# A change to a kernel

A Trainium2 kernel in raw Bass. Each change is traced through the code before it is run; then its result is given, and at the end why.

## The inputs

From the reference program:

~~~python
D_MODEL = 1024
BATCH = 1
SEQ = 256
DEPTH = 2
N_MIXERS = 3
N_HEADS = 8
HEAD_DIM = D_MODEL // N_HEADS
ROT_DIM = HEAD_DIM // 4
ROPE_THETA = 500000.0
MOBA_BLOCK = 256
MOBA_TOPK = 3
Q_CHUNK = 16
POOL_WINDOWS = (2, 4, 8, 16)
N_POOL_GROUPS = len(POOL_WINDOWS)
POOL_GROUP_DIM = D_MODEL // N_POOL_GROUPS
CONV_WIDTH = 3
D_FF = 4 * D_MODEL
NORM_EPS = 1e-6
NEG_INF = -1e30
CHUNK = 64
N_A_LAYERS = DEPTH // 2
N_B_LAYERS = DEPTH - N_A_LAYERS
MLA_HEADS = 8
Q_LORA = 384
KV_LORA = 256
NOPE_DIM = 128
ROPE_DIM = 64
V_DIM = 128
ROPE_THETA_2 = 10000.0
Q_BLOCK = 128
B_HEADS = 16
B_HEAD_DIM = 64
LEFT_CHUNKS = 8
BAND = (LEFT_CHUNKS + 1) * CHUNK
MAX_REL = 256
REL_TABLE = MAX_REL + CHUNK
D_FF_2 = -(-8 * D_MODEL // (3 * 256)) * 256
EPS = 1e-6
_drawn_inputs = setup_inputs
def setup_inputs(seed=0):
    out = dict(first_inputs(seed))
    for name, value in second_inputs(seed + 1).items():
        if name != "x":
            out[name + "_2"] = value
    return out
def setup_inputs(seed=0):
    import zlib
    import numpy as np
    out = dict(_drawn_inputs(seed))
    spreads = {}
    factors = {'norm_mix': 4.478, 'mla_g_q_2': 4.225, 'b_rel_table_2': 3.767}
    for name, (base, spread) in spreads.items():
        noise = np.random.default_rng([zlib.crc32(name.encode()), seed]).standard_normal(out[name].shape)
        drawn = base * np.exp(spread * noise) if base else spread * noise
        out[name] = __import__('jax').numpy.asarray(drawn.astype(out[name].dtype))
    for name, factor in factors.items():
        out[name] = (out[name] * factor).astype(out[name].dtype)
    return out
~~~

## The kernel

This version passes the check below. Parts that the changes do not touch are left out, as marked.

~~~python
from contextlib import ExitStack
import concourse.bass as bass
from concourse import mybir
F32 = mybir.dt.float32
F32R = mybir.dt.float32r
I32 = mybir.dt.int32
ALU = mybir.AluOpType
ACT = mybir.ActivationFunctionType
P = 128
T = 256
TT = T // P
D = 1024
# ... lines 13 to 16 left out
SLOTS = 4
# ... lines 18 to 40 left out
def plan():
    def add(kind, n, width=W):
        first = len(CHUNKS)
        CHUNKS.extend((kind, i, width) for i in range(n))
        return first
    def mlp(layer):
        first = len(CHUNKS)
# ... lines 48 to 54 left out
        first = len(CHUNKS)
# ... lines 56 to 79 left out
AT = plan()
# ... lines 81 to 83 left out
def place():
    ffn = {AT["ffn0"] + m for m in range(2, 3 * NF)} | {AT["ffn1"] + m for m in range(2, 3 * NF)}
    slot, prev, nth = [], [], []
    last = [-SLOTS + s for s in range(SLOTS)]
# ... lines 88 to 93 left out
        last[s] = c
# ... lines 95 to 106 left out
def two_blocks(nc, a, out):
    with ExitStack() as ctx:
# ... lines 109 to 168 left out
        ps = ctx.enter_context(nc.psum_tensor("ps", [P, 8 * HALF], F32))
        def bank(b, lo=0, hi=HALF):
# ... lines 171 to 174 left out
        w_used = sem("w_used")
# ... lines 176 to 191 left out
        x_ready = sem("x_ready")
# ... lines 193 to 199 left out
        acc_part = sem("acc_part")
# ... lines 201 to 225 left out
        v_copied = sem("v_copied")
        kT_copied = sem("kT_copied")
        vs_copied = sem("vs_copied")
# ... lines 229 to 252 left out
        mlp = [Ffn("mlp0", AT["mlp0"]), Ffn("mlp1", AT["mlp1"])]
        ffn = [Ffn("ffn0", AT["ffn0"]), Ffn("ffn1", AT["ffn1"])]
        moba = Attn("moba", 8, 128.0 ** -0.5, 0)
        mla = Attn("mla", 8, 192.0 ** -0.5, 16)
        chk = Attn("chk", 16, 1.0, 32)
        mla.by_row = q_scale
        XR = {"mix0": 0, "mlp0": 1, "mix1": 2, "mlp1": 3, "final": 4, "pre0": 5, "fpre0": 6,
              "kvsrc": 7, "pre1": 7, "fpre1": 8}
        TURN = {"mix0": 0, "mlp0": 1, "mlp1": 2, "pre0": 3, "lora": 4, "fpre0": 5, "kvsrc": 6,
                "pre1": 7, "fpre1": 8}
        XSR = {"mix0": 0, "mlp0": 1, "mix1": 2, "mlp1": 3, "pre0": 4, "lora": 5, "fpre0": 6,
               "kvsrc": 7, "pre1": 8, "fpre1": 9}
        ACTN = {"mix0": 0, "mlp0": 1, "mix1": 2, "mlp1": 3, "pre0": 4, "lora": 5, "fpre0": 6,
                "kvsrc": 7, "pre1": 8, "fpre1": 9}
        ACC = {"wo": 0, "mlp0": 1, "mlp1": 2, "mwo": 3, "ffn0": 4, "bwo": 5, "ffn1": 6}
# ... lines 268 to 274 stand in the diff
        POSTS = {"post0": "fpre0", "fpost0": "kvsrc", "post1": "fpre1"}
        GATE, UP = 6, 4
        def turned_bank(name, p):
            return 4 + (p % 2 if name in SPLIT_ENTRY else p)
        def quarter(name, p):
            h, t = (p % 2, p // 2) if name in BY_TILES else (p // 2, p % 2)
            return h, t, slice(h * HALF, (h + 1) * HALF)
        def act_quarter(acts, name, p):
            h, t, _ = quarter(name, p)
            return acts[:, 4 * h:4 * h + 4, t * P:(t + 1) * P]
# ... lines 285 to 294 left out
        LORA_PARTS = ((0, 0, 3), (1, 0, 3), (0, 3, 6), (1, 3, 6))
# ... lines 296 to 306 left out
        def source(kind, i):
# ... lines 308 to 313 left out
            if kind == "wa":
# ... lines 315 to 348 left out
        def row(name, lo=0, hi=D):
# ... lines 350 to 356 left out
        def _(sp):
# ... lines 358 to 416 left out
            for t in range(TT):
                for h in range(2):
                    sp.wait_ge(x_ready, 4 * 9 + 2 * t + h + 1)
# ... lines 420 to 422 left out
        BOTH = "both token tiles"
        def norm_stat(name, t, what, lo=0, hi=1):
# ... lines 425 to 432 left out
        def _(pool):
# ... lines 434 to 471 left out
            wait_row(pool, "kvsrc")
# ... lines 473 to 485 left out
        def split_stats(act, sum_squares, root, name, done, acc):
            for t in range(TT):
                for h in range(2):
                    p = 2 * t + h
                    act.wait_ge(*((acc_part, 3 * acc + p + 1) if p < 3 else (w_used, done)))
# ... lines 491 to 495 left out
        def post_stats(act, sum_squares, root, name, done, acc):
            act.wait_ge(acc_part, 3 * acc + 2)
# ... lines 498 to 515 left out
        def _(act):
# ... lines 517 to 527 left out
            def hi_before(c):
                while cursor[0] < NCH and PREV[cursor[0]] < c:
                    hi_next()
# ... lines 531 to 554 left out
            def root(name, t, width=1):
                count = 2 if t is BOTH else 1
                act.wait_ge(var_ready, 2 * NORM[name] + (2 if t is BOTH else t + 1))
                nc.scalar.activation(norm_stat(name, t, 2, 0, width), norm_stat(name, t, 1, 0, width),
                                     ACT.Sqrt).then_inc(root_ready, count)
            def stats(name, rooted=True):
                for t in range(TT):
                    act.wait_ge(x_ready, x_done(name, t))
# ... lines 563 to 567 left out
            def copy_turned(name, parts=range(4)):
                for p in parts:
                    act.wait_ge(turned, 4 * TURN[name] + p + 1)
                    nc.scalar.activation(act_quarter(act_hi, name, p),
                                         bank(turned_bank(name, p)).rearrange("p (k t) -> p k t", t=P),
                                         ACT.Copy).then_inc(act_hi_ready, 1)
# ... lines 574 to 715 left out
            def copy_qkv(i):
                n = QKV_ORDER[i]
                hi_before(2 * i + 1)
# ... lines 719 to 727 left out
            hi_before(10)
# ... lines 729 to 732 left out
            attention(moba, AT["wo"], last_values)
            hi_before(AT["wo"] + 2)
            copy_turned("mlp0")
            stats("mlp0")
            mlp_layer(mlp[0], 0)
            hi_before(mlp[0].first + 31)
            for t in range(TT):
                for h in range(2):
                    p = 2 * t + h
                    act.wait_ge(x_ready, 4 * XR["mix1"] + p + 1)
                    if t:
                        act.wait_ge(squares, squares_before("mix1") + p - 1)
                    sum_squares("mix1", t, x[:, t, h * HALF:(h + 1) * HALF], HALF, h)
                root("mix1", t)
                if t == 0:
                    act.wait_ge(scale_ready, 4)
                    nc.scalar.activation(band[:, :, 0:T], const_band[:, :, 0:T], ACT.Copy,
                                         scale=norm_stat("mix1", 0, 6)).then_inc(band_first, 1)
# ... lines 751 to 753 left out
            hi_before(AT["pool"])
            copy_turned("mlp1")
            stats("mlp1")
            mlp_layer(mlp[1], 1)
            hi_before(mlp[1].first + 31)
            copy_turned("pre0", (0, 1))
# ... lines 760 to 765 stand in the diff
                sum_squares("pre0", t, x[:, t, :], D)
# ... lines 767 to 772 stand in the diff
                sum_squares("lora", t, lora_acc(t, 0, QL), QL, 0)
                sum_squares("lora", t, lora_acc(t, QL, QL + KVL), KVL, 1)
            def copy_lora(p):
                t, k0, k1 = LORA_PARTS[p]
                act.wait_ge(turned, 4 * TURN["lora"] + p + 1)
                n = min(k1, 5) - k0
                b = LORA_BANKS[p]
                nc.scalar.activation(act_hi[:, k0:k0 + n, t * P:(t + 1) * P],
# ... lines 781 to 794 left out
                    nc.scalar.activation(kT[:, 4 * j + 2 * b:4 * j + 2 * b + 2, :].rearrange("p h t -> p (h t)"),
                                         bank((2, 0)[j] + b), ACT.Copy).then_inc(kn_copied, 1)
            def copy_values(j):
                act.wait_ge(w_used, AT["ukv"] + j + 1)
# ... lines 799 to 824 stand in the diff
                    copy_keys(1)
                if h == 3:
                    copy_values(1)
            attention(mla, AT["mwo"], last_heads)
            hi_before(AT["mwo"] + 2)
            split_stats(act, sum_squares, root, "post0", AT["mwo"] + 4, ACC["mwo"])
            ffn_layer(ffn[0], "fpre0", "post0")
            hi_before(ffn[0].first + 32)
            split_stats(act, sum_squares, root, "fpost0", ffn[0].first + 33, ACC["ffn0"])
# ... lines 834 to 837 left out
            copy_turned("kvsrc", (0,))
            root("fpost0", 1)
            copy_turned("kvsrc", (1,))
            hi_before(AT["kvk"])
            copy_turned("kvsrc", (2, 3))
            copy_keys_rest(0)
            hi_before(AT["kvk"] + 1)
            stats("kvsrc", rooted=False)
            copy_keys_rest(1)
            root("kvsrc", BOTH)
            preload(ACT.Exp)
            hi_before(AT["kvk"] + 2)
            copy_keys_rest(2)
            hi_before(AT["kvk"] + 3)
            copy_keys_rest(3)
            act.wait_ge(diagonal_ready, 2 * SPREAD["kvsrc"] + 2)
# ... lines 854 to 863 stand in the diff
            pair_step(chk, 1)
            for j in range(2, KT + 1):
                pair_step(chk, j)
                if j < KT - 2:
                    hi_half()
            split_stats(act, sum_squares, root, "post1", AT["bwo"] + 4, ACC["bwo"])
            ffn_layer(ffn[1], "fpre1", "post1")
            post_stats(act, sum_squares, root, "fpost1", ffn[1].first + 33, ACC["ffn1"])
        @block.vector
        def _(dve):
# ... lines 874 to 883 left out
            def lo_before(c):
                while cursor[0] < NCH and PREV[cursor[0]] < c:
                    lo_next()
# ... lines 887 to 898 left out
            def lo_next():
                if half_done[0]:
                    lo_half()
                    return
                q = cursor[0]
                lo_part(SLOT[q], CHUNKS[q][2], q + 1)
                cursor[0] += 1
            def mean_square(name, t, widths=(D,), before=None):
                dve.wait_ge(squares, squares_after(name, 1 if t is BOTH else t))
                for tile in (range(TT) if t is BOTH and before else (t,)):
                    for i, w in enumerate(widths):
                        ins = nc.vector.tensor_scalar(norm_stat(name, tile, 1, i, i + 1),
                                                      norm_stat(name, tile, 0, i, i + 1),
                                                      norm_stat(before, tile, 4) if before else 1.0 / w, EPS,
                                                      ALU.mult, ALU.add)
                ins.then_inc(var_ready, 2 if t is BOTH else 1)
            def inverse_root(name, t, widths=(D,), mean=True, before=None):
# ... lines 916 to 920 left out
                dve.wait_ge(root_ready, 2 * NORM[name] + (2 if t is BOTH else t + 1))
# ... lines 922 to 936 left out
            def norm(name):
# ... lines 938 to 962 left out
            def gained(name, p):
# ... lines 964 to 967 left out
                dve.wait_ge(x_ready, 4 * XR[level] + p + 1 if name in BY_QUARTERS + BY_TILES else x_done(name, t))
# ... lines 969 to 976 left out
            def split_turned(name, parts=range(4)):
                for p in parts:
                    dve.wait_ge(act_hi_ready, 4 * ACTN[name] + p + 1)
                    nc.vector.tensor_tensor(act_quarter(act_lo, name, p),
                                            bank(turned_bank(name, p)).rearrange("p (k t) -> p k t", t=P),
                                            act_quarter(act_hi, name, p).bitcast(F32), ALU.subtract)\
                        .then_inc(act_lo_ready, 1)
# ... lines 984 to 1048 left out
            def update_x(name, t):
# ... lines 1050 to 1055 left out
                for h in range(2):
                    cols = slice(h * HALF, (h + 1) * HALF)
                    nc.vector.scalar_tensor_tensor(out=x[:, t, cols], in0=y_gained[:, t, cols],
                                                   scalar=norm_stat(name, t, 6), in1=x[:, t, cols],
                                                   op0=ALU.mult, op1=ALU.add).then_inc(x_ready, 1)
                if t == TT - 1:
                    dve.sem_inc(row_used, 2)
            def post(name, before=None, then=None):
                wait_row(dve, name)
                for t in range(TT):
# ... lines 1066 to 1068 left out
                    for h in range(2):
                        cols = slice(h * HALF, (h + 1) * HALF)
                        nc.vector.scalar_tensor_tensor(out=x[:, t, cols], in0=xs[:, t, cols],
                                                       scalar=norm_stat(name, t, 6), in1=x[:, t, cols],
                                                       op0=ALU.mult, op1=ALU.add).then_inc(x_ready, 1)
# ... lines 1074 to 1076 left out
            def sum_entry(name, waits):
                def add(p):
                    h, t, cols = quarter(name, p)
                    dve.wait_ge(*waits[p])
                    nc.vector.tensor_tensor(x[:, t, cols], x[:, t, cols], bank(2 * t + h), ALU.add)\
                        .then_inc(x_ready, 1)
# ... lines 1083 to 1153 left out
            def mlp_layer(f, between=None):
                n0, last = f.first, f is mlp[1]
# ... lines 1156 to 1238 left out
            dve.sem_inc(x_ready, 4)
# ... lines 1240 to 1311 left out
            def pool_entry():
                def st(t, k, lo=0, hi=1):
                    return norm_stat("mix1", t, k, lo, hi)
                def add(p):
                    t, h = p // 2, p % 2
                    cols = slice(h * HALF, (h + 1) * HALF)
                    dve.wait_ge(*((acc_part, 3 * ACC["mlp0"] + p + 1) if p < 3 else (w_used, mlp[0].first + 32)))
                    nc.vector.scalar_tensor_tensor(out=x[:, t, cols], in0=bank(p), scalar=norm_stat("mlp0", t, 4),
                                                   in1=x[:, t, cols], op0=ALU.mult, op1=ALU.add).then_inc(x_ready, 1)
# ... lines 1321 to 1328 left out
                def newton(t):
                    dve.wait_ge(root_ready, 2 * NORM["mix1"] + t + 1)
# ... lines 1331 to 1336 left out
                gained("mix1", 0)
                add(1)
                gained("mix1", 1)
# ... lines 1340 to 1343 left out
                gained("mix1", 2)
                variance(1)
                gained("mix1", 3)
# ... lines 1347 to 1350 left out
            mlp_layer(mlp[0], scale_pool_weights)
            pool_entry()
            lo_before(mlp[0].first + 29)
            for b in range(4):
                dve.wait_ge(act_hi_ready, 4 * ACTN["mix1"] + b + 1)
                nc.vector.tensor_tensor(act_lo[:, 2 * b:2 * b + 2, :], by_token(bank(4 + b)),
                                        act_hi[:, 2 * b:2 * b + 2, :].bitcast(F32), ALU.subtract).then_inc(act_lo_ready, 1)
            lo_before(mlp[0].first + 31)
            sum_entry("mlp1", [(pool_part, p + 1) for p in range(3)] + [(w_used, AT["pool"] + 1)])
            late_roots("mlp1", square=True)
            def both_gains():
                wait_row(dve, "final")
                wait_row(dve, "pre0")
                link(nc.vector.tensor_tensor(row("pre0"), row("pre0"), row("final"), ALU.mult))
            mlp_layer(mlp[1], both_gains)
            for p in range(4):
                h, t, cols = quarter("pre0", p)
                dve.wait_ge(*((acc_part, 3 * ACC["mlp1"] + p + 1) if p < 3 else (w_used, mlp[1].first + 32)))
# ... lines 1369 to 1386 stand in the diff
            link(nc.vector.tensor_scalar(norm_stat("final", BOTH, 4), norm_stat("final", BOTH, 4), 1.0 / D, None,
                                         ALU.mult))
# ... lines 1389 to 1395 stand in the diff
            def rope_keys(t):
                k0 = QL + KVL
                tmp = [junk[:, D - (q + 1) * ROT2:D - q * ROT2] for q in range(4)]
                rope((lora_acc(t, k0, k0 + ROT2), lora_acc(t, k0 + ROT2, k0 + 2 * ROT2)),
                     (xs[:, t, k0:k0 + ROT2], xs[:, t, k0 + ROT2:k0 + 2 * ROT2]),
                     cos[:, t, ROT1:NA], sin[:, t, ROT1:NA], ROT2, tmp).then_inc(kr_roped, 1)
            def split_lora(p):
                t, k0, k1 = LORA_PARTS[p]
                n = min(k1, 5) - k0
                dve.wait_ge(act_hi_ready, 4 * ACTN["lora"] + p + 1)
                if k1 == 6:
                    dve.wait_ge(kr_copied, t + 1)
                nc.vector.tensor_tensor(
                    act_lo[:, k0:k0 + n, t * P:(t + 1) * P],
                    bank(LORA_BANKS[p], 0, n * P).rearrange("p (k t) -> p k t", t=P),
                    act_hi[:, k0:k0 + n, t * P:(t + 1) * P].bitcast(F32), ALU.subtract)\
                    .then_inc(act_lo_ready, 1)
# ... lines 1413 to 1427 stand in the diff
            link(nc.vector.tensor_tensor(norm_stat("pre0", BOTH, 4), norm_stat("pre0", BOTH, 6),
                                         norm_stat("pre0", BOTH, 6), ALU.mult))
            dve.wait_ge(squares, squares_after("lora", 1))
# ... lines 1431 to 1435 left out
            for t in range(TT):
                ins = nc.vector.tensor_scalar(norm_stat("lora", t, 1, 0, 2), norm_stat("lora", t, 1, 0, 2),
                                              norm_stat("pre0", t, 4), EPS, ALU.mult, ALU.add)
# ... lines 1439 to 1445 left out
            for t in range(TT):
                ins = nc.vector.tensor_scalar(norm_stat("lora", t, 6, 0, 2), norm_stat("lora", t, 5, 0, 2),
                                              norm_stat("pre0", t, 6), None, ALU.mult)
            link(ins)
            k0 = QL + KVL
            dve.wait_ge(kr_roped, 2)
            for t in range(TT):
                nc.vector.tensor_scalar(xs[:, t, QL:k0], xs[:, t, QL:k0], norm_stat("lora", t, 6, 1, 2), None,
                                        ALU.mult)
                nc.vector.tensor_scalar(xs[:, t, k0 + 64:k0 + 128], xs[:, t, k0:k0 + 64], norm_stat("pre0", t, 6),
                                        None, ALU.mult)
                link(nc.vector.tensor_scalar(xs[:, t, k0:k0 + 64], xs[:, t, k0:k0 + 64], norm_stat("pre0", t, 6),
                                             None, ALU.mult))
                dve.sem_inc(xs_ready, 1)
            nc.vector.tensor_scalar(q_scale[:, 0, :], norm_stat("lora", BOTH, 6), mla.scale, None, ALU.mult)
            link(nc.vector.tensor_scalar(q_scale[:, 1, :], norm_stat("lora", BOTH, 6), -mla.scale, None, ALU.mult))
# ... lines 1462 to 1468 left out
            lo_before(AT["wa"] + 3)
# ... lines 1470 to 1476 left out
            def copy_values(j):
                dve.wait_ge(w_used, AT["ukv"] + j + 1)
                nc.vector.tensor_copy(V[:, 1, j * HALF:(j + 1) * HALF], bank((1, 3)[j])).then_inc(v_copied, 1)
            copy_values(0)
            lo_before(AT["uqr"] + 1)
            def last_heads(h):
                if h == 2:
                    lo_before(AT["uqr"] + 2)
                if h == 3:
                    copy_values(1)
                if h == mla.heads - 1:
                    for t in range(TT):
                        link(nc.vector.tensor_scalar(x[:, t, :], x[:, t, :], norm_stat("final", t, 6), None,
                                                     ALU.mult))
                if h == mla.heads + 3:
                    premix("post0")
            attention(mla, lambda h: (chunked[:, P:T], chunked), AT["mwo"], last_heads)
            lo_before(AT["mwo"] + 2)
            post_entry("post0")
            ffn_layer(ffn[0], "fpre0", "post0")
            post_entry("fpost0", "fpre0")
# ... lines 1498 to 1501 left out
            lo_before(AT["kvk"] - 2)
            update_x("fpost0", 0)
            lo_before(AT["kvk"] - 1)
# ... lines 1505 to 1507 left out
            lo_before(AT["kvk"])
            diagonals("kvsrc")
            lo_before(AT["kvk"] + 1)
            sum_keys(2)
            lo_before(AT["kvk"] + 2)
            sum_keys(3)
            copy_scales("kvsrc")
            nc.vector.tensor_scalar(query_row[:, :], scale_row[:, :], 64.0 ** -0.5, None, ALU.mult)
            dve.wait_ge(keys_summed, 4)
            for j in range(4):
                nc.vector.tensor_tensor(kT[:, 2 * j:2 * j + 2, :], kT[:, 2 * j:2 * j + 2, :], scales_2, ALU.mult)\
                    .then_inc(kT_copied, 1)
                if j == 0:
                    lo_before(AT["kvk"] + 3)
            for p in range(4):
                gained("pre1", p)
# ... lines 1524 to 1533 stand in the diff
                                        query_scales_2, ALU.mult).then_inc(qT_copied, 1)
            def biases(h):
                dve.wait_ge(bias_loaded[h % 8], 32 * (h // 8 + 1))
                return (bias[:, h % 8, P - 1::-1], bias[:, h % 8, ::-1])
            for j in range(4):
                lo_before(AT["bq"] + j)
# ... lines 1540 to 1555 left out
            ffn_layer(ffn[1], "fpre1", "post1")
            post("fpost1", "fpre1")
        @block.tensor
        def _(pe):
            def wait_chunk(value):
                pe.wait_ge(lo_ready, value)
            def product(dst, left, right, start, stop, **kw):
                nc.tensor.matmul(dst, lhsT=left[0], rhs=right[0], start=start, stop=False, **kw)
                nc.tensor.matmul(dst, lhsT=left[0], rhs=right[1], start=False, stop=False, **kw)
                return nc.tensor.matmul(dst, lhsT=left[1], rhs=right[0], start=False, stop=stop, **kw)
            def slot(c):
                s = SLOT[c]
                return (whi[:, s, :], wlo[:, s, :])
            def cols(w, lo, hi):
# ... lines 1570 to 1576 stand in the diff
                    nc.tensor.matmul(bank(b, 0, T), lhsT=ident, rhs=const[:, C_BAND:C_BAND + T],
                                     start=True, stop=True)
            def turn(name, blocks=((0, 4), (4, 8)), parts=range(4)):
                if name == "mix0":
                    pe.wait_ge(const_loaded, 16)
                    for _ in range(8):
                        nc.tensor.matmul(bank(7, 0, P), lhsT=ident, rhs=ident, start=True, stop=True)
                for p in parts:
                    h, t, _ = quarter(name, p)
                    if name in BUSY:
                        keep_busy(BUSY[name][p], 7)
                    pe.wait_ge(xs_ready, 4 * XSR[name] + p + 1)
                    k0, k1 = blocks[h]
                    for k in range(k0, k1):
                        ins = nc.tensor.transpose(bank(turned_bank(name, p), (k - k0) * P, (k - k0 + 1) * P),
                                                  xs[:, t, k * P:(k + 1) * P], ident)
                    ins.then_inc(turned, 1)
                if name in BUSY and 3 in parts:
                    keep_busy(BUSY[name][4], 0)
            def turn_lora(p):
                t, k0, k1 = LORA_PARTS[p]
                pe.wait_ge(xs_ready, 4 * XSR["lora"] + p + 1)
                for k in range(k0, k1):
                    ins = nc.tensor.transpose(bank(LORA_BANKS[p], (k - k0) * P, (k - k0 + 1) * P),
                                              xs[:, t, k * P:(k + 1) * P], ident)
                ins.then_inc(turned, 1)
            def wait_acts(name, count=4):
# ... lines 1604 to 1610 stand in the diff
                    for k in rows_of:
                        ins = product(bank(2 * t + half), left(k0 + k, t),
# ... lines 1613 to 1620 stand in the diff
                    for k in range(KT):
                        if enter and f == 0 and k % 4 == 0:
                            wait_acts(enter, 3 + k // 4 if enter in BY_TILES else 2 + 2 * (k // 4))
                        ins = product(bank(b, f * T, (f + 1) * T),
                                      cols(w, k * FC + f * P, k * FC + (f + 1) * P), acts(k),
                                      start=k == 0, stop=k == KT - 1)
                return ins
            def wide_out(w, b, enter=None):
                for f in range(2):
                    for k in range(KT):
                        if enter and f == 0 and k % 4 == 0:
                            wait_acts(enter, 3 + k // 4 if enter in BY_TILES else 2 + 2 * (k // 4))
# ... lines 1633 to 1639 left out
            def enter_by_tiles(name, w, b):
                turn(name, parts=(0, 1))
                keep_busy(BUSY_ENTRY[name], 7)
                for t in range(TT):
                    for kh in range(2):
                        wait_acts(name, 2 * t + kh + 1)
                        for f in range(2):
                            if (t, kh, f) == (0, 1, 1):
                                turn(name, parts=(2, 3))
                            main, rest = (half[:, f, t * P:(t + 1) * P] for half in wide(b))
                            both = bank(b + f).rearrange("p (a t) -> p a t", t=T)[:, :, t * P:(t + 1) * P]
                            for k in range(4 * kh, 4 * kh + 4):
# ... lines 1652 to 1663 left out
                                           rhs=probs[:, t, 0:P], start=True, stop=True)
                ins.then_inc(scale_row_made, 1)
            def head_out(first, k, final, tiles=range(TT)):
                c = first + k // 2
# ... lines 1668 to 1677 stand in the diff
                        for half in range(2):
                            ins = product(bank(2 * t + half), acts(k, t * P, (t + 1) * P),
                                          cols(slot(c), at + half * HALF, at + (half + 1) * HALF),
                                          start=k == 0, stop=False, skip_group_check=True)
                    if k % 2 and tiles[-1] == TT - 1:
# ... lines 1683 to 1691 left out
            def attention(at, score, value, w_o, final, fill):
                for h in range(at.heads + 3):
# ... lines 1694 to 1701 left out
                    if h < 4:
                        keep_busy(BUSY[at][h], 7)
# ... lines 1704 to 1744 left out
            def pairs_from(at, first, score, value, w_o, final):
                for j in range(first, KT + 1):
                    k = j - 2
                    turn_pair(at, j - 1, 0)
                    if k:
                        head_out(w_o, k - 1, final, (1,))
                    turn_pair(at, j - 1, 1)
                    pe.wait_ge(at.o_lo, k + 1)
                    head_out(w_o, k, final, (0,))
# ... lines 1754 to 1756 left out
                head_out(w_o, KT - 2, final, (1,))
                pe.wait_ge(at.o_lo, KT)
                head_out(w_o, KT - 1, final, (0,))
                head_out(w_o, KT - 1, final, (1,))
            def mlp_layer(f, norm, final):
                n0 = f.first
                def up(c, i, value, b, early=False):
                    wait_chunk(value)
                    if not early:
                        pe.wait_ge(f.summed, i - 1)
                    wide_out(slot(c), b).then_inc(w_used, 1)
                def down(c, i, value, first=False, last=False):
# ... lines 1769 to 1776 stand in the diff
                down(n0 + 2, 0, n0 + 3, first=True)
                with pe.Fori(0, (NM - 2) // 2) as n:
                    for u in range(2):
                        c = n0 + 3 + 2 * u
                        up(c, n * 2 + 2 + u, n * 4 + (c + 1), (GATE, UP)[u])
                        down(c + 1, n * 2 + 1 + u, n * 4 + (c + 2))
                down(n0 + 31, NM - 1, n0 + 32, last=True)
            def ffn_layer(f, norm):
                n0 = f.first
                def gate_up(c, i, value, first=False, spread=False):
                    wait_chunk(value)
                    if first:
                        enter_by_tiles(norm, slot(c), GATE).then_inc(w_used, 1)
                    else:
                        pe.wait_ge(f.summed, i * 2 - 1)
                        wide_out(slot(c), GATE).then_inc(w_used, 1)
                    if spread:
                        spread_scales(norm)
                    wait_chunk(value + 1)
                    if not first:
                        pe.wait_ge(f.summed, i * 2)
                    wide_out(slot(c + 1), UP).then_inc(w_used, 1)
                def down(c, i, value, first=False, last=False):
# ... lines 1800 to 1807 stand in the diff
                with pe.Fori(2, NF) as i:
                    gate_up(n0 + 5, i, i * 3 + (n0 + 6 - 6))
                    down(n0 + 7, i - 1, i * 3 + (n0 + 8 - 6))
                down(n0 + 32, NF - 1, n0 + 33, last=True)
            turn("mix0")
            def qkv_products(i, kh):
                c = 2 * i + kh
                if c == 0:
                    wait_acts("mix0", 2)
                    for h in range(2):
                        pe.wait_ge(*((lo_ready, 1) if h else (first_half_lo, 1)))
                        for t in range(TT):
                            for k in range(2 * h, 2 * h + 2):
                                ins = product(bank(t), acts(k, t * P, (t + 1) * P),
                                              cols(slot(c), k * HALF, (k + 1) * HALF), start=k == 0, stop=False)
# ... lines 1823 to 1825 left out
                if i >= 2 and kh == 0:
                    pe.wait_ge(qkv_a, i - 1)
                    pe.wait_ge(qkv_v, i - 1)
                if i == 0:
                    wait_acts("mix0", 2 * kh + 2)
                for t in range(TT):
                    for k in range(4):
                        ins = product(bank(2 * (i % 2) + t), acts(4 * kh + k, t * P, (t + 1) * P),
                                      cols(slot(c), k * HALF, (k + 1) * HALF),
                                      start=kh == 0 and k == 0, stop=kh == 1 and k == 3)
# ... lines 1836 to 1868 left out
            attention(moba,
                      lambda h, t, o: nc.tensor.matmul(o, lhsT=qT[:, h, t * P:(t + 1) * P], rhs=kT[:, h, keys(t)],
                                                       start=True, stop=True),
                      lambda h, k: V[:, k, h * HD1:(h + 1) * HD1], AT["wo"], TILES, last_values)
            mlp_layer(mlp[0], "mlp0", TILES)
            pe.wait_ge(masks_loaded, 16)
            keep_busy(5, 7)
            for t in range(TT):
                lo, hi = ((0, T), (T, 3 * P))[t]
                pe.wait_ge(xs_ready, 4 * XSR["mix1"] + 2 * t + 2)
# ... lines 1879 to 1887 left out
            for n, (h, t) in enumerate(TILES):
                wait_acts("mix1", 2 * h + 2)
                for g in (2 * h, 2 * h + 1):
                    for k in range(2):
                        ins = product(bank(2 * t + h, (g % 2) * FC, (g % 2 + 1) * FC),
                                      acts(2 * g + k, t * P, (t + 1) * P),
                                      cols(slot(c), (2 * g + k) * FC, (2 * g + k + 1) * FC),
# ... lines 1895 to 1903 stand in the diff
                    wait_chunk(c + 1)
                    for k in range(2):
                        for lo, hi in ((0, 352), (352, 704)):
                            ins = product(lora_acc(t, lo, hi), acts(2 * j + k, t * P, (t + 1) * P),
                                          cols(slot(c), k * 704 + lo, k * 704 + hi),
# ... lines 1909 to 1911 left out
                    if n == 3 and j == 2:
                        turn_lora(0)
                if n < 2:
                    turn("pre0", parts=(2 + n,))
                if n == 2:
                    ins.then_inc(acc_wa, 1)
            def queries_of(t, k):
                return product(bank(6 + t), acts(k, t * P, (t + 1) * P),
                               cols(slot(AT["uqr"]), k * HALF, (k + 1) * HALF), start=k == 0, stop=k == 2)
# ... lines 1921 to 1929 stand in the diff
            ins.then_inc(w_used, 1)
            pe.wait_ge(squares, squares_after("lora", 1))
            pe.wait_ge(kr_roped, 2)
            for j in range(2):
                c = AT["uq"] + j
                wait_chunk(c + 1)
                for h in range(4):
                    for k in range(3):
                        at = k * HALF + h * P
                        ins = product(bank((2, 4)[j] + h // 2, (h % 2) * T, (h % 2 + 1) * T),
                                      cols(slot(c), at, at + P), acts(k), start=k == 0, stop=k == 2)
                ins.then_inc(w_used, 1)
                if j == 0:
                    turn_lora(2)
                    turn_lora(3)
            def keys_up(j):
                c = AT["ukv"] + j
                wait_chunk(c + 1)
                for h in range(4):
                    for k in range(2):
                        ins = product(bank((2, 0)[j] + h // 2, (h % 2) * T, (h % 2 + 1) * T),
                                      cols(slot(c), k * D + h * 256, k * D + h * 256 + 128), acts(3 + k),
                                      start=k == 0, stop=k == 1)
                ins.then_inc(k_done, 1)
            def values_up(j):
                c = AT["ukv"] + j
                for t in range(TT):
                    for k in range(2):
                        vals = tuple(w[:, k * D:(k + 1) * D].rearrange("p (h d) -> p h d", d=256)[:, :, 128:256]
                                     for w in slot(c))
                        ins = product(bank((0, 2)[j] + t), acts(3 + k, t * P, (t + 1) * P), vals,
                                      start=k == 0, stop=k == 1)
                ins.then_inc(w_used, 1)
            wait_acts("lora", 4)
# ... lines 1964 to 1970 stand in the diff
                for t in range(TT):
                    ins = nc.tensor.transpose(bank(4 + q // 2, (q % 2) * T + t * P, (q % 2) * T + (t + 1) * P),
# ... lines 1973 to 1978 stand in the diff
                if h == 2:
                    pe.wait_ge(vs_copied, 1)
                    pe.wait_ge(v_copied, 1)
                    keys_up(1)
                if h == 3:
                    values_up(1)
                if h == 4:
                    pe.wait_ge(kn_copied, 4)
                    pe.wait_ge(vs_copied, 2)
                    pe.wait_ge(v_copied, 2)
# ... lines 1989 to 1993 left out
            attention(mla, mla_score, lambda h, k: V[:, k, h * HD1:(h + 1) * HD1], AT["mwo"], TILES, last_heads)
            ffn_layer(ffn[0], "fpre0")
            for j in range(4):
                c = AT["kvk"] + j
                wait_chunk(c + 1)
                if j == 0:
                    enter_by_tiles("kvsrc", slot(c), GATE).then_inc(w_used, 1)
# ... lines 2001 to 2003 left out
                wide_out(slot(c), (GATE, UP)[j % 2]).then_inc(w_used, 1)
            spread_scales("kvsrc")
            for n in range(2):
                if n:
                    pe.wait_ge(kT_copied, 1)
# ... lines 2009 to 2033 stand in the diff
                tiles_out(slot(c), 3 - j, columns=(0,))
                if j == 2:
                    pe.wait_ge(qT_copied, 2)
# ... lines 2037 to 2039 left out
                tiles_out(slot(c), 3 - j, columns=(1,)).then_inc(w_used, 1)
# ... lines 2041 to 2044 left out
            pairs_from(chk, 2, chunk_score, chunk_value, AT["bwo"], TILES)
            ffn_layer(ffn[1], "fpre1")
# ... lines 2047 to 2087 left out
~~~

## The check

Each version is built for the chip and then run in the instruction-level simulator with its race detector on. The run must end, and the outputs must be finite and agree with the reference within bounds. A version can fail by a data race, a semaphore race, a deadlock, NaN or inf, wrong values, a read of memory that it has not written, or a refusal by the build. The simulator fills memory that was never written with NaN and refuses most reads of bytes that still belong to an earlier tile.

## Change 1, to the kernel above

~~~diff
--- before.py
+++ after.py
@@ -268,7 +268,7 @@
         BY_QUARTERS = ("final", "pre0")
         def x_done(name, t):
             return 4 * XR[name] + (3 + t if name in BY_QUARTERS else 2 * (t + 1))
-        BY_TILES = ("mlp0", "mix1", "mlp1", "fpre0", "kvsrc", "pre1", "fpre1")
+        BY_TILES = ("mlp0", "mix1", "mlp1", "fpre0", "kvsrc", "fpre1")
         TAKEN_AT = {"pre0": "final"}
         SPREAD = {"fpre0": 0, "kvsrc": 1, "fpre1": 2}
         SPLIT_ENTRY = ("mlp0", "mlp1", "fpre0", "kvsrc", "fpre1")
@@ -760,6 +760,7 @@
             hi_before(AT["wa"])
             stats("final")
             copy_turned("pre0", (2,))
+            hi_before(AT["wa"] + 1)
             for t in range(TT):
                 act.wait_ge(x_ready, x_done("pre0", t))
                 act.wait_ge(squares, squares_after("pre0", t) - 1)
@@ -767,6 +768,7 @@
                 if t == 0:
                     copy_turned("pre0", (3,))
             hi_before(AT["wa"] + 2)
+            root("pre0", BOTH)
             def lora_squares(t):
                 act.wait_ge(kr_roped, t + 1)
                 act.wait_ge(squares, squares_after("lora", t) - 2)
@@ -799,26 +801,25 @@
                 nc.scalar.activation(V[:, 0, j * HALF:(j + 1) * HALF], bank((0, 2)[j]), ACT.Copy)\
                     .then_inc(vs_copied, 1)
             copy_lora(0)
+            hi_before(AT["wa"] + 3)
             lora_squares(0)
             copy_lora(1)
             lora_squares(1)
-            root("pre0", BOTH)
-            hi_before(AT["wa"] + 3)
+            hi_before(AT["wa"] + 4)
             act.wait_ge(var_ready, 2 * NORM["lora"] + 2)
             nc.scalar.activation(stat[:, 2, 2 * NORM["lora"]:2 * NORM["lora"] + 2, :],
                                  stat[:, 1, 2 * NORM["lora"]:2 * NORM["lora"] + 2, :], ACT.Sqrt)\
                 .then_inc(root_ready, 2)
             preload(ACT.Exp)
-            hi_before(AT["wa"] + 4)
             copy_q(0)
             copy_lora(2)
             copy_lora(3)
             hi_before(AT["uqr"] + 1)
             copy_q(1)
             copy_keys(0)
-            copy_values(0)
             copy_qr(act, 0)
             copy_qr(act, 1)
+            copy_values(0)
             hi_before(AT["uqr"] + 2)
             def last_heads(h):
                 if h == 2:
@@ -854,10 +855,11 @@
             for n in range(2):
                 c = AT["kvv"] + 2 * n
                 hi_before(c + 1)
+                if n:
+                    copy_turned("pre1")
                 act.wait_ge(w_used, c + 2)
                 nc.scalar.activation(V2[:, 0, n * HALF:(n + 1) * HALF], bank(2 * n), ACT.Copy,
                                      scale=norm_stat("kvsrc", 0, 6)).then_inc(vs_copied, 1)
-            copy_turned("pre1")
             hi_before(AT["bq"] + 2)
             pair_step(chk, 0)
             hi_before(AT["bq"] + 3)
@@ -1369,18 +1371,18 @@
                 nc.vector.scalar_tensor_tensor(out=x[:, t, cols], in0=bank(2 * t + h), scalar=norm_stat("mlp1", t, 4),
                                                in1=x[:, t, cols], op0=ALU.mult, op1=ALU.add).then_inc(x_ready, 1)
                 gained("pre0", p)
-                if p == 1:
-                    lo_before(mlp[1].first + 30)
                 if p == 2:
                     split_turned("pre0", (0,))
-            split_turned("pre0", (1,))
+                    lo_before(mlp[1].first + 30)
+                    split_turned("pre0", (1,))
+            lo_next()
+            mean_square("final", BOTH)
             lo_before(AT["wa"])
-            mean_square("final", BOTH)
+            split_turned("pre0", (2,))
             for p in range(4):
                 h, t, cols = quarter("pre0", p)
                 nc.vector.tensor_tensor(x[:, t, cols], x[:, t, cols], row("final")[:, cols], ALU.mult)\
                     .then_inc(x_ready, 1)
-            split_turned("pre0", (2,))
             inverse_root("final", BOTH, mean=False)
             link(nc.vector.tensor_tensor(norm_stat("final", BOTH, 4), norm_stat("final", BOTH, 6),
                                          norm_stat("final", BOTH, 6), ALU.mult))
@@ -1389,7 +1391,6 @@
             split_turned("pre0", (3,))
             dve.wait_ge(x_ready, 4 * XR["pre0"] + 4)
             dve.sem_inc(row_used, 2)
-            lo_before(AT["wa"] + 2)
             def lora_gained(t):
                 nc.vector.tensor_tensor(xs[:, t, 0:QL + KVL], lora_acc(t, 0, QL + KVL), row("lora", 0, QL + KVL),
                                         ALU.mult).then_inc(xs_ready, 1)
@@ -1413,15 +1414,17 @@
             wait_row(dve, "lora")
             dve.wait_ge(acc_wa, 1)
             lora_gained(0)
+            mean_square("pre0", BOTH, before="final")
+            lo_before(AT["wa"] + 1)
+            split_lora(0)
             rope_keys(0)
-            split_lora(0)
             dve.wait_ge(w_used, AT["wa"] + 4)
             lora_gained(1)
             dve.wait_ge(xs_ready, 4 * XSR["lora"] + 2)
             release_row()
-            mean_square("pre0", BOTH, before="final")
+            rope_keys(1)
             split_lora(1)
-            rope_keys(1)
+            lo_before(AT["wa"] + 2)
             inverse_root("pre0", BOTH, mean=False, before="final")
             def lora_stat(k):
                 return stat[:, k, 2 * NORM["lora"]:2 * NORM["lora"] + 2, :]
@@ -1524,10 +1527,11 @@
             for n in range(2):
                 c = AT["kvv"] + 2 * n
                 lo_before(c + 1)
+                if n:
+                    split_turned("pre1")
                 dve.wait_ge(w_used, c + 2)
                 nc.vector.tensor_scalar(V2[:, 1, n * HALF:(n + 1) * HALF], bank(2 * n + 1),
                                         norm_stat("kvsrc", 1, 6), None, ALU.mult).then_inc(v_copied, 1)
-            split_turned("pre1")
             def copy_queries(j):
                 dve.wait_ge(w_used, AT["bq"] + j + 1)
                 nc.vector.tensor_tensor(qT[:, 2 * j:2 * j + 2, :], by_token(bank((4, 5, 1, 0)[j])),
@@ -1570,7 +1574,7 @@
                 return (w[0][:, lo:hi], w[1][:, lo:hi])
             def acts(k, lo=0, hi=T):
                 return (act_hi[:, k, lo:hi], act_lo[:, k, lo:hi])
-            BUSY = {"pre0": (2, 1, 0, 0, 0), moba: (0, 0, 0, 0), mla: (0, 0, 0, 0)}
+            BUSY = {moba: (0, 0, 0, 0), mla: (0, 0, 0, 0)}
             BUSY_ENTRY = {"mlp0": 3, "mlp1": 3, "fpre0": 7, "kvsrc": 7, "fpre1": 7}
             def keep_busy(n, b):
                 for _ in range(n):
@@ -1604,7 +1608,7 @@
                 pe.wait_ge(act_lo_ready, 4 * ACTN[name] + count)
             QUARTERS = [(h, t) for h in range(2) for t in range(TT)]
             TILES = [(h, t) for t in range(TT) for h in range(2)]
-            def rows_out(w, k0, left, first, last, final=None, rows_of=(0, 1), tiles=range(TT)):
+            def rows_out(w, k0, left, first, last, final=None, rows_of=(0, 1), tiles=range(TT), turned_amid=None):
                 for n, (half, t) in enumerate(final or TILES):
                     if t not in tiles:
                         continue
@@ -1613,8 +1617,10 @@
                                       cols(w, k * D + half * HALF, k * D + (half + 1) * HALF),
                                       start=first and k == 0, stop=last and k == 1,
                                       skip_group_check=True)
-                    if final and n < 3:
-                        ins.then_inc(acc_part, 1)
+                    if final:
+                        ins.then_inc(*((acc_part, 1) if n < 3 else (w_used, 1)))
+                    if turned_amid and n >= 2:
+                        turn(turned_amid, parts=(n - 2,))
                 return ins
             def tiles_out(w, b, enter=None, columns=(0, 1)):
                 for f in columns:
@@ -1668,10 +1674,7 @@
                 if k % 2 == 0 and tiles[0] == 0:
                     wait_chunk(c + 1)
                 if k == KT - 1:
-                    ins = rows_out(slot(c), k - 1, lambda k, t: acts(k, t * P, (t + 1) * P), False, True, final, (1,),
-                                   tiles)
-                    if tiles[-1] == TT - 1:
-                        ins.then_inc(w_used, 1)
+                    rows_out(slot(c), k - 1, lambda k, t: acts(k, t * P, (t + 1) * P), False, True, final, (1,), tiles)
                 else:
                     at = (k % 2) * D
                     for t in tiles:
@@ -1769,8 +1772,11 @@
                     wait_chunk(value)
                     pe.wait_ge(f.lo_done, i + 1)
                     hi, lo = (last_hhi, last_hlo) if last else (hhi, hlo)
-                    rows_out(slot(c), 0, lambda k, t: (hi[:, k, t * P:(t + 1) * P], lo[:, k, t * P:(t + 1) * P]),
-                             first, last, final if last else None).then_inc(w_used, 1)
+                    ins = rows_out(slot(c), 0, lambda k, t: (hi[:, k, t * P:(t + 1) * P], lo[:, k, t * P:(t + 1) * P]),
+                                   first, last, final if last else None,
+                                   turned_amid="pre0" if last and norm == "mlp1" else None)
+                    if not last:
+                        ins.then_inc(w_used, 1)
                 wait_chunk(n0 + 1)
                 enter_by_tiles(norm, slot(n0), GATE).then_inc(w_used, 1)
                 up(n0 + 1, 1, n0 + 2, UP, early=True)
@@ -1800,8 +1806,10 @@
                     wait_chunk(value)
                     pe.wait_ge(f.lo_done, i + 1)
                     hi, lo = (last_hhi, last_hlo) if last else (hhi, hlo)
-                    rows_out(slot(c), 0, lambda k, t: (hi[:, k, t * P:(t + 1) * P], lo[:, k, t * P:(t + 1) * P]),
-                             first, last, TILES if last else None).then_inc(w_used, 1)
+                    ins = rows_out(slot(c), 0, lambda k, t: (hi[:, k, t * P:(t + 1) * P], lo[:, k, t * P:(t + 1) * P]),
+                                   first, last, TILES if last else None)
+                    if not last:
+                        ins.then_inc(w_used, 1)
                 gate_up(n0, 0, n0 + 1, True)
                 gate_up(n0 + 2, 1, n0 + 3, spread=True)
                 down(n0 + 4, 0, n0 + 5, first=True)
@@ -1895,9 +1903,10 @@
                                       start=k == 0, stop=k == 1)
                 ins.then_inc(pool_part if n < 3 else w_used, 1)
             mlp_layer(mlp[1], "mlp1", QUARTERS)
-            turn("pre0", parts=(0, 1))
             for n in range(4):
                 half, t = n // 2, n % 2
+                if n < 2:
+                    pe.wait_ge(x_ready, 4 * XR["final"] + 3 + n)
                 wait_acts("pre0", n + 1)
                 for j in (2 * half, 2 * half + 1):
                     c = AT["wa"] + j
@@ -1921,9 +1930,9 @@
             wait_chunk(AT["uqr"] + 1)
             wait_acts("lora", 1)
             for k in range(3):
+                if k == 2:
+                    turn_lora(1)
                 queries_of(0, k)
-            turn_lora(1)
-            keep_busy(2, 4)
             wait_acts("lora", 2)
             for k in range(3):
                 ins = queries_of(1, k)
@@ -1964,7 +1973,6 @@
             pe.wait_ge(kr_copied, 2)
             pe.wait_ge(qn_copied, 2)
             keys_up(0)
-            values_up(0)
             pe.wait_ge(qr_roped, 1)
             pe.wait_ge(qn_copied, 4)
             for q in range(4):
@@ -1973,6 +1981,7 @@
                                               qr_tok[:, t, q * P:(q + 1) * P], ident)
                 if q % 2:
                     ins.then_inc(qr_turned, 1)
+            values_up(0)
             pe.wait_ge(kn_copied, 2)
             pe.wait_ge(qrT_copied, 2)
             def last_heads(h):
@@ -2009,25 +2018,28 @@
                 for kh in range(2):
                     c = AT["kvv"] + 2 * n + kh
                     wait_chunk(c + 1)
+                    if n and kh:
+                        pe.wait_ge(kT_copied, 4)
+                        turn("pre1", parts=(0, 1))
                     for t in range(TT):
                         for k in range(4):
                             ins = product(bank(2 * n + t), acts(4 * kh + k, t * P, (t + 1) * P),
                                           cols(slot(c), k * HALF, (k + 1) * HALF),
                                           start=kh == 0 and k == 0, stop=kh == 1 and k == 3)
                     ins.then_inc(w_used, 1)
-            pe.wait_ge(kT_copied, 4)
-            turn("pre1")
+            turn("pre1", parts=(2, 3))
             def chunk_score(h, t, o):
                 lo = 64 * (h % 2)
                 return nc.tensor.matmul(o, lhsT=qT[lo:lo + 64, h // 2, t * P:(t + 1) * P],
                                         rhs=kT[lo:lo + 64, h // 2, keys(t)], start=True, stop=True)
             def chunk_value(h, k):
                 return V2[:, k, h * 64:(h + 1) * 64]
-            pe.wait_ge(vs_copied, 4)
-            pe.wait_ge(v_copied, 4)
             for j in range(4):
                 c = AT["bq"] + j
                 wait_chunk(c + 1)
+                if j == 2:
+                    pe.wait_ge(vs_copied, 4)
+                    pe.wait_ge(v_copied, 4)
                 if j < 2:
                     tiles_out(slot(c), 4 + j, "pre1" if j == 0 else None).then_inc(w_used, 1)
                     continue
~~~

### Trace

1. Hunks in order.
- `BY_TILES` loses "pre1", which alters `quarter`, the `gained` wait and the `tiles_out` entry counts.
- ACT gets `hi_before(AT["wa"] + 1)`, and `root("pre0", BOTH)` moves up.
- ACT `hi_before(AT["wa"] + 3)` and `+ 4` move up; `copy_values(0)` goes behind `copy_qr`.
- ACT and DVE handle "pre1" inside the kvv loop at n=1, before the V2 copy.
- DVE pre0: `lo_before`, `lo_next`, `mean_square` and `split_turned` are reordered.
- DVE lora: `mean_square`, `lo_before`, `split_lora` and `rope_keys` are reordered.
- PE: `BUSY` loses pre0. `rows_out` gives the final `w_used` itself and may turn pre0 parts 0 and 1 midway. `head_out` and both `down`s drop their increment when last.
- PE: two x_ready waits before wa; `turn_lora(1)` falls between the queries; `values_up(0)` follows the qr transposes.
- PE: `turn("pre1")` is split, and the vs/v_copied waits move to j == 2.

2. w_used count. `rows_out` with `final` gives acc_part at n=0..2 and w_used at n=3. TILES is (0,0),(1,0),(0,1),(1,1) as (half, t). With tiles=(0,) only n=0,1 run; with (1,) n=2,3. So w_used rises once per last chunk, on its last matmul, in `head_out`, mlp and ffn alike. Non-final `down`, the Fori ones included, still adds one. No count changes.

3. Does turning pre0 inside the last mlp1 `down` hit live banks or a cycle? Parts 0 and 1 write banks 4 and 5 (`4 + p`). The last up, i = 15, used UP = 4, but `down` first waits `f.lo_done` at 16, after the hidden tile's split. Part 0 follows n=2 and waits xs_ready 4*4+1 = 17; `gained("pre0", 0)` needs only the add on bank 0, released by acc_part at n=0. Part 1 follows n=3 and needs 18, from p=1, released at n=1. DVE at p=2 does `split_turned` 0 and 1 before the p=3 add; that waits for part 1 to be turned, which needs nothing from p=2 or p=3. No cycle.

4. The early split lets PE start wa sooner. Are banks 0..3 still being added into x? The adds go p=0 bank 0, p=1 bank 2, p=2 bank 1, p=3 bank 3, with x_ready 17..20. PE waits `4 * XR["final"] + 3 + n`: 19 at n=0, so banks 0 and 1 are read, and 20 at n=1, so 2 and 3 are. The p=3 add waits `w_used` at mlp1.first+32, which n=3 gives before the turn. The new wait closes this, assuming `lora_acc(t)` lies in banks 2t and 2t+1; its lines are left out.

5. Weight splits. The last down is first+31, so with four slots wa+2 follows first+30 and wa+3 follows first+31. `lo_before(first + 30)` covers wa and wa+1, which PE n=0,1 read; `lo_next()` takes wa+2, whose hi half ACT makes in `hi_before(first + 31)` before copying pre0. `lo_before(AT["wa"])` takes wa+3 after ACT's `hi_before(AT["wa"])`. The placement lines are left out; the old pair of calls covered the same span.

6. Final and pre0 statistics. ACT `stats("final")` needs x_ready 19 and 20, and its root needs var_ready from `mean_square("final", BOTH)`. DVE reaches that after `lo_next`, with nothing awaited that comes after `stats`. The in-place multiply of x still follows `mean_square`, hence ACT's reads. `split_turned("pre0", (2,))` waits for a copy ACT makes after `stats`, from a turn after PE n=0. ACT's new `hi_before(wa + 1)` needs chunk wa consumed, at PE n=1, which needs counts 2 and x_ready 20, both behind DVE already. The pre0 squares need x_ready 23 and 24, from the multiply, which waits on no squares of pre0. No cycle.

7. Does the early `root("pre0", BOTH)` on ACT deadlock? It waits on `mean_square("pre0", ...)`, which on DVE follows `lora_gained(0)` and `acc_wa`, given by PE n=2. That needs acts count 3 and the wa chunks, all earlier on DVE. The squares are issued by ACT before the root. ACT then does `copy_lora(0)`; DVE `split_lora(0)` waits for that alone, then ropes tile 0; ACT `lora_squares(0)` waits kr_roped 1. ACT's intervening `hi_before(wa + 3)` needs chunk wa+2 consumed at PE n=3, before j=3 and `turn_lora(0)`. The order still keeps ACT off lora banks while DVE reads them, since `lora_gained` and `rope_keys` of a tile precede its squares.

8. uqr. `lo_before(wa + 1)` supplies the chunk with predecessor wa before `split_lora(0)`, so `queries_of(0, 0)` can start. `turn_lora(1)` between k=1 and k=2 waits xs_ready 22, from `lora_gained(1)`, which needs w_used wa+4 from PE already past. Could it write bank 6 during an open group? Had LORA_BANKS[1] been 6, the old order would have destroyed the finished queries. Other banks keep their own bits per the Trainium skill's PSUM page. Then `rope_keys(1)`, `split_lora(1)`; ACT's `copy_lora(1)` needs only the turn. var_ready and root_ready keep the order final, pre0, lora.

9. Moved `values_up(0)`. It writes banks 0 and 1; qr transposes use 4 and 5, keys_up(0) 2 and 3. PE order is keys, transposes, values; ACT order is copy_keys, copy_qr twice, copy_values, which matches. DVE's `copy_values(0)` awaits `values_up(0)`; the transposes wait `qr_roped`, whose producer is left out, but nothing printed places it after that copy. qrT_copied 2 no longer implies vs_copied 1, yet `h == 2` waits both vs_copied 1 and v_copied 1, and v_copied was never implied.

10. pre1. Parts are now (h0,t0),(h0,t1),(h1,t0),(h1,t1); gained, turn, copy and split share `quarter`. At n=1, kh=1, PE waits kT_copied 4, which DVE gives before the kvv loop, then turns parts 0 and 1 into banks 4 and 5. ACT and DVE overwrite act_hi/act_lo 0:4 while PE may read acts. Which? kh=1 reads 4..7; the kh=0 reads of 0..3 precede the turns, and matmuls complete in program order per the TensorE page. Parts 2 and 3, rows 4:8, are turned after the last kvv product. Under the old `quarter`, part 1 would have been h=1; the list change prevents that.

11. Waits after it. `tiles_out` enters with 2 + 2*(k//4): 2 at k=0, 4 at k=4. Bank 4 (j=0) and bank 5 (j=1) are emptied by count 2. At j=2 and 3 banks 1 and 0 are written after vs_copied 4 and v_copied 4. ACT's and DVE's V2 copies now follow all pre1 parts, which depend only on kvv products; chunk kvv+3 was split in the n=0 round. No cycle.

12. Weighing: nothing is certain or likely to fail. The riskiest access is overwriting activations 0:4 during the last kvv chunk, closed by `turn("pre1", parts=(0, 1))` standing after kh=0 with kh=1 reading 4..7. Residual doubt is only the unseen lines for placement and lora banks. A pass is forecast.

Verdict before the run: it passes the check (chance of passing: 86 in 100).

### Result

The version passed the check. It also gave the right result on a Trainium2 chip.

## Why change 1 passed

A near version failed with a data race:

~~~text
PsumBankConflict: PSUM bank conflict (core 0): PE WRITE(ps) and the earlier DVE READ(ps) both use PSUM bank 3, partitions 0-31, and nothing orders them: the earlier instruction is DVE instruction #383 and engine PE is only synchronized with DVE instructions through #382.
[cut]
~~~

From that version to this one:

~~~diff
--- before.py
+++ after.py
@@ -1906,4 +1906,6 @@
             for n in range(4):
                 half, t = n // 2, n % 2
+                if n < 2:
+                    pe.wait_ge(x_ready, 4 * XR["final"] + 3 + n)
                 wait_acts("pre0", n + 1)
                 for j in (2 * half, 2 * half + 1):
~~~

The place most likely to break is the start of the `wa` products, where PE overwrites banks that DVE is still adding into `x`. DVE now runs `split_turned("pre0", (1,))` at p=2, ahead of the p=3 add that reads `bank(2 * t + h)` = bank 3. `wait_acts("pre0", 2)` at n=1 therefore no longer covers that add. In the kernel before the change, `split_turned("pre0", (1,))` stood after the whole loop, so the same wait did.

The new line `pe.wait_ge(x_ready, 4 * XR["final"] + 3 + n)` restores the order. The adds raise x_ready to 17, 18, 19 and 20, and at n=1 PE waits for 20, the p=3 add.

The near version lacks only this wait. Its message names a PE write and DVE read #383 on bank 3, with PE synchronized only through #382. Likely #382 is the split of part 1, #383 the p=3 add, and the write a product into `lora_acc(1, ...)`; the lines placing `lora_acc` are left out.

The deciding rule, that two engines on one bank and quadrant must be ordered whatever the addresses, is in the message and on the Trainium skill's PSUM page. The near version on a chip: not run; that page says such an overlap raises an error and may return wrong data.

The trace in hindsight. Step 4 decided it: it asked whether banks 0 to 3 were still being read and closed it with the x_ready wait, 19 at n=0 and 20 at n=1. Step 11 is too broad where it says the V2 copies follow all pre1 parts: only the n=1 copies do, since `copy_turned("pre1")` and `split_turned("pre1")` stand under `if n:` and the n=0 copies come before them. Recounted, the adds read banks 0, 2, 1, 3, and part 1 is split before the bank 3 add. At n=0 the wait for 19 repeats what `wait_acts("pre0", 1)` already covers; 20 is the one that matters. Step 12 named the `act_hi` rows 0:4 as riskiest; that access is sound, and the near version failed at step 4's place instead. Steps 4, 5, 7, 8, 9 and 10 lean on left-out lines (`lora_acc`, placement, increments, `LORA_BANKS`, the `qr_roped` producer). The pass settles these doubts for the simulator, and the chip run gave the right result.

To carry over. When a change moves an increment ahead of a PSUM read on the same engine, check each wait on that semaphore that had also stood for the read, and look for a new wait on the read's own increment before the bank is rewritten.
